# A change to a kernel

A Trainium2 kernel in Tile for eight cores. Each change is traced through the code before it is run; then its result is given, and at the end why.

## The inputs

From the reference program:

~~~python
D_MODEL = 1024
BATCH = 1
SEQ = 2048
DEPTH = 1
D_MIX = D_MODEL
D_CONV = D_MIX // 2
CONV_GROUPS = 8
CONV_WIDTH = 3
D_DELTA = D_MIX - D_CONV
DN_HEADS = 4
DN_HEAD_DIM = D_DELTA // DN_HEADS
DN_CONV_WIDTH = 4
DN_CHUNK = 64
N_GROUPS = 4
EXPERTS_PER_GROUP = 8
N_EXPERTS = N_GROUPS * EXPERTS_PER_GROUP
TOP_K = 2
D_EXPERT = D_MODEL // 4
MOE_BLOCK = 128
LN_EPS = 1e-5
RMS_EPS = 1e-6
DEEP_ALPHA = (2 * DEPTH) ** 0.25
DEEP_BETA = (8 * DEPTH) ** -0.25
IN_SPLITS = [D_CONV, D_CONV, D_CONV, 3 * D_DELTA, D_DELTA, DN_HEADS, DN_HEADS]
D_IN = sum(IN_SPLITS)
kernel_name = "hymba_conv_gdn_hiermoe_deepnorm_adaln"
_drawn_inputs = setup_float32
def setup_float32(seed: int = 0) -> dict:
    key = jax.random.key(0)
    ks = jax.random.split(key, 24)
    f32 = jnp.float32
    nrm = lambda k, shape, s: jax.random.normal(k, shape, f32) * s
    dt = jnp.exp(jax.random.uniform(ks[10], (DEPTH, DN_HEADS), f32, math.log(1e-3), math.log(1e-1)))
    return {
        "x": nrm(ks[0], (BATCH, SEQ, D_MODEL), 1.0),
        "c": nrm(ks[1], (BATCH, D_MODEL), 1.0),
        "w_ada": nrm(ks[2], (DEPTH, D_MODEL, 6 * D_MODEL), D_MODEL ** -0.5),
        "b_ada": nrm(ks[3], (DEPTH, 6 * D_MODEL), 0.01),
        "w_in": nrm(ks[4], (DEPTH, D_MODEL, D_IN), D_MODEL ** -0.5),
        "conv_w": nrm(ks[5], (DEPTH, CONV_WIDTH, D_CONV), CONV_WIDTH ** -0.5),
        "conv_norm_w": 1.0 + nrm(ks[6], (DEPTH, D_CONV), 0.01),
        "dn_conv_w": nrm(ks[7], (DEPTH, DN_CONV_WIDTH, 3 * D_DELTA), DN_CONV_WIDTH ** -0.5),
        "dn_A_log": jnp.log(jax.random.uniform(ks[8], (DEPTH, DN_HEADS), f32, 1.0, 16.0)),
        "dn_dt_bias": dt + jnp.log(-jnp.expm1(-dt)),
        "dn_norm_w": 1.0 + nrm(ks[9], (DEPTH, DN_HEAD_DIM), 0.01),
        "w_out": nrm(ks[11], (DEPTH, D_MIX, D_MODEL), D_MIX ** -0.5 * DEEP_BETA),
        "ln1_g": 1.0 + nrm(ks[12], (DEPTH, D_MODEL), 0.01),
        "ln1_b": nrm(ks[13], (DEPTH, D_MODEL), 0.01),
        "w_grp": nrm(ks[14], (DEPTH, D_MODEL, N_GROUPS), D_MODEL ** -0.5),
        "b_grp": nrm(ks[15], (DEPTH, N_GROUPS), 0.01),
        "w_exp": nrm(ks[16], (DEPTH, D_MODEL, N_EXPERTS), D_MODEL ** -0.5),
        "b_exp": nrm(ks[17], (DEPTH, N_EXPERTS), 0.01),
        "w_gate": nrm(ks[18], (DEPTH, N_EXPERTS, D_MODEL, D_EXPERT), D_MODEL ** -0.5),
        "w_up": nrm(ks[19], (DEPTH, N_EXPERTS, D_MODEL, D_EXPERT), D_MODEL ** -0.5),
        "w_down": nrm(ks[20], (DEPTH, N_EXPERTS, D_EXPERT, D_MODEL), D_EXPERT ** -0.5 * DEEP_BETA),
        "ln2_g": 1.0 + nrm(ks[21], (DEPTH, D_MODEL), 0.01),
        "ln2_b": nrm(ks[22], (DEPTH, D_MODEL), 0.01),
    }
def setup_float32(seed=0):
    import zlib
    import numpy as np
    out = dict(_drawn_inputs(seed))
    spreads = {}
    factors = {'b_ada': 3.171,
     'conv_norm_w': 8.0,
     'dn_norm_w': 8.0,
     'ln1_g': 3.837,
     'ln1_b': 3.66,
     'b_grp': 33.462,
     'b_exp': 8.0,
     'ln2_g': 30.684,
     'ln2_b': 31.103}
    for name, (base, spread) in spreads.items():
        noise = np.random.default_rng([zlib.crc32(name.encode()), seed]).standard_normal(out[name].shape)
        drawn = base * np.exp(spread * noise) if base else spread * noise
        out[name] = __import__('jax').numpy.asarray(drawn.astype(out[name].dtype))
    for name, factor in factors.items():
        out[name] = (out[name] * factor).astype(out[name].dtype)
    return out
def setup_inputs():
    return {k: jnp.asarray(v).astype(jnp.bfloat16) for k, v in setup_float32(0).items()}
~~~

## The kernel

This version passes the check below. Parts that the changes do not touch are left out, as marked.

~~~python
import numpy as np
from concourse import mybir
import concourse.bass as bass
from concourse.libnrt import CoreAddress, get_dma_mask_from_physical, logical_to_physical_core_id
F32, F16, BF, FR = mybir.dt.float32, mybir.dt.float16, mybir.dt.bfloat16, mybir.dt.float32r
ALU, ACT = mybir.AluOpType, mybir.ActivationFunctionType
G8 = [list(range(8))]
CAP = 48
ALPHA = 2.0 ** 0.25
LN_EPS, RMS_EPS = 1e-5, 1e-6
def input_shard_spec():
    return {}
def const_tables():
# ... lines 14 to 16 left out
    for lv in range(7):
        b = 1 << lv
# ... lines 19 to 23 left out
def kernel(tc, ins, outs):
# ... lines 25 to 30 left out
    V, S, G, T = nc.vector, nc.scalar, nc.gpsimd, nc.tensor
    def mm(o, l, r, start=True, stop=True):
        return T.matmul(o, l, r, start=start, stop=stop)
    def rsqrt(o, i, eps, tmp, scale=1.0):
        S.activation(tmp, i, ACT.Ln, bias=eps, scale=scale)
        S.activation(o, tmp, ACT.Exp, scale=-0.5)
    def silu(o, p, th, pc):
        V.tensor_scalar(pc, p, -40.0, None, ALU.max)
        S.activation(th, pc, ACT.Exp, scale=-1.0)
        S.activation(th, th, ACT.Ln, bias=1.0)
        S.activation(th, th, ACT.Exp, scale=-1.0)
        V.tensor_tensor(o, th, pc, ALU.mult)
    from contextlib import ExitStack
    top = ExitStack()
    with top:
        per = top.enter_context(tc.sbuf_pool(name="persist", bufs=1))
        S.preload_act_table_set("natural_log_exp_and_others")
        epst = per.tile([128, 3], F32, name="epst")
        V.memset(epst[:, 2:3], LN_EPS / ALPHA ** 2)
        V.memset(epst[:, 0:1], RMS_EPS)
        V.memset(epst[:, 1:2], LN_EPS)
        pid = nc.sync.partition_id()
        K16 = per.tile([128, 11 * 128 + CAP], F16, name="K16")
        K32 = per.tile([128, 256], F32, name="K32")
        ident, triu = K16[:, 0:128], K16[:, 128:256]
        blk64 = K16[:, 9 * 128:1280]
        ident32, triu32 = K32[:, 0:128], K32[:, 128:256]
        identb = per.tile([128, 128], BF, name="identb")
        ones32 = per.tile([128, 128], F32, name="ones32")
        onesb = per.tile([128, 128], FR, name="onesb")
        modT = per.tile([128, 8, 6], F32, name="modT")
        modT48 = modT[:].rearrange("p r i -> p (r i)")
        prm = per.tile([128, 128], F32, name="prm")
        prmB = per.tile([128, 37], F32, name="prmB")
        xt = per.tile([128, 2, 1024], BF, name="xt")
        wo16 = per.tile([128, 8, 1024], F16, name="wo16", tag="wo16")
# ... lines 67 to 77 stand in the diff
            browA = p1.tile([2, 128], BF, name="browA")
            browB = p1.tile([4, 128], BF, name="browB")
            wadaA = p1.tile([128, 8, 256], BF, name="wadaA", tag="hT")
            wadaB = p1.tile([128, 8, 512], BF, name="wadaB", tag="vkuw")
            xh = p1.tile([3, 1024], BF, name="xh", tag="Lm")
            wz = p1.tile([128, 8, 520], BF, name="wz")
            alog = p1.tile([128, 2, 4], BF, name="alog")
            hm = p1.tile([128, 1], F32, name="hm")
            nc.sync.dma_start(out=crow[:], in_=ins["c"][0].rearrange("(k p) -> k p", p=128))
            nc.sync.dma_start(out=K16[:, 0:256], in_=c16[:, 0:256])
            wav = ins["w_ada"][0].rearrange("(k p) n -> p k n", p=128)
            nc.sync.dma_start(out=wadaA[:], in_=wav[:, :, bass.ds(pid * 256, 256)])
            nc.sync.dma_start(out=browA[:], in_=ins["b_ada"][0, bass.ds(pid * 256, 256)].rearrange("(k p) -> k p", p=128))
            rows = 0
            prow_at = {}
            for nm, r in (("conv_w", 12), ("dn_conv_w", 48)):
                ap = ins[nm][0].rearrange("t (m p) -> (t m) p", p=128)
# ... lines 95 to 97 left out
            for c in range(2):
                nc.sync.dma_start(out=xt[:, c, :], in_=ins["x"][0, bass.ds(pid * 256 + c * 128, 128), :])
            nc.sync.dma_start(out=xh[:], in_=ins["x"][0, bass.ds((pid * 256 + 2045) % 2048, 3), :])
            nc.sync.dma_start(out=hm[:], in_=hmask[bass.ds(pid, 1), :].rearrange("o p -> p o"))
            wiv = ins["w_in"][0].rearrange("(k p) n -> p k n", p=128)
# ... lines 103 to 112 left out
            for i, nm in enumerate(("dn_A_log", "dn_dt_bias")):
                nc.sync.dma_start(out=alog[:, i, :], in_=ins[nm][0:1, :].to_broadcast([128, 4]))
            V.memset(ones32[:], 1.0)
            V.tensor_copy(onesb[:], ones32[:])
            V.tensor_copy(identb[:], ident)
# ... lines 118 to 122 left out
            silu(cs[:, 0], pc[:, 0:8], cs[:, 0], cs[:, 1])
            V.tensor_copy(cT[:], cs[:, 0])
            V.tensor_tensor(cl[:], cs[:, 0], cT[:], ALU.subtract)
            pm = ps()
            mm(pm[:, 0:2], browA[:], identb[0:2, 0:2], True, False)
            for kk in range(8):
                for i in range(2):
                    mm(pm[:, i:i + 1], wadaA[:, kk, i * 128:(i + 1) * 128], cT[:, kk:kk + 1], False, False)
                    mm(pm[:, i:i + 1], wadaA[:, kk, i * 128:(i + 1) * 128], cl[:, kk:kk + 1], False, kk == 7 and i == 1)
            mymod = p1.tile([128, 6], F32, name="mymod")
            modA = per.tile([128, 8, 2], F32, name="modA")
            modB = per.tile([128, 8, 4], F32, name="modB")
            V.tensor_copy(mymod[:, 0:2], pm[:, 0:2])
# ... lines 136 to 140 left out
            V.tensor_copy(modT48[:, 0:16], mA)
# ... lines 142 to 144 left out
            load_win(1536, 2048)
            nc.sync.dma_start(out=K32[:], in_=c32[:, :])
            nc.sync.dma_start(out=K16[:, 256:], in_=c16[:, 256:])
            for q, nm in enumerate(("ln1_g", "ln1_b", "ln2_g", "ln2_b")):
                nc.sync.dma_start(out=prowB[8 * q:8 * q + 8, :], in_=ins[nm][0].rearrange("(m p) -> m p", p=128))
            nc.sync.dma_start(out=prowB[32:36, :], in_=ins["conv_norm_w"][0].rearrange("(m p) -> m p", p=128))
            nc.sync.dma_start(out=prowB[36:37, :], in_=ins["dn_norm_w"][0].rearrange("(m p) -> m p", p=128))
            load_win(2560, 3072)
            nc.sync.dma_start(out=wadaB[:], in_=wav[:, :, bass.ds(2048 + pid * 512, 512)])
            nc.sync.dma_start(out=browB[:], in_=ins["b_ada"][0, bass.ds(2048 + pid * 512, 512)].rearrange("(k p) -> k p", p=128))
            load_win(512, 768)
# ... lines 156 to 161 stand in the diff
            mm(pp[:, 0:rows], prow[0:rows, :], identb[0:rows, 0:rows])
            V.tensor_copy(prm[:, 0:rows], pp[:, 0:rows])
            at = prow_at
            diag = p1.tile([128, 60, 128], BF, name="diag")
            for n in [12 + t * 12 + m for m in (4, 5, 6, 7, 0, 1, 2, 3, 8, 9, 10, 11) for t in range(4)] + list(range(12)):
                if n < 12 or (n - 12) % 12 >= 8:
                    G.tensor_scalar_mul(diag[:, n, :], identb[:], prm[:, n:n + 1])
                elif n % 2:
                    V.tensor_scalar(diag[:, n, :], identb[:], prm[:, n:n + 1], None, ALU.mult)
                else:
                    S.activation(diag[:, n, :], identb[:], ACT.Copy, scale=prm[:, n:n + 1])
            hT = p1.tile([128, 8, 260], F16, name="hT", tag="hT")
            s1p = p1.tile([128, 8], F32, name="s1p")
            V.tensor_scalar_add(s1p[:], modT48[:, 8:16], 1.0)
            pxh = ps(BF, 1024)
            for k in range(8):
                T.transpose(pxh[:, 4 * k:4 * k + 3], xh[:, k * 128:(k + 1) * 128], identb[0:3, 0:3])
            px = []
            for q in range(2):
                p = pf(BF, 1024)
                for k in range(4):
                    for c in range(2):
                        T.transpose(p[:, k * 256 + c * 128:k * 256 + c * 128 + 128], xt[:, c, (q * 4 + k) * 128:(q * 4 + k + 1) * 128], identb[:])
# ... lines 185 to 187 left out
            V.tensor_tensor(hh[:, :, 0:3], pxh_v, s1p[:].unsqueeze(2).to_broadcast([128, 8, 3]), ALU.mult)
            V.tensor_tensor(hh[:, :, 0:3], hh[:, :, 0:3], modT48[:, 0:8].unsqueeze(2).to_broadcast([128, 8, 3]), ALU.add)
            V.tensor_scalar_mul(hT[:, :, 1:4], hh[:, :, 0:3], hm[:, 0:1])
            for k in range(8):
                src = px[k // 4][:, (k % 4) * 256:(k % 4) * 256 + 256]
                if k % 3 == 2:
                    S.activation(hT[:, k, 4:260], src, ACT.Identity, bias=modT48[:, k:k + 1], scale=s1p[:, k:k + 1])
                else:
                    V.tensor_scalar(hT[:, k, 4:260], src, s1p[:, k:k + 1], modT48[:, k:k + 1], ALU.mult, ALU.add)
# ... lines 197 to 215 left out
            def gates1():
                V.tensor_copy(dtb[:], alog[:, 1, :])
                V.tensor_tensor(sa[:], ba[:, :, 4:8], dtb[:].unsqueeze(1).to_broadcast([128, 2, 4]), ALU.add)
# ... lines 219 to 224 left out
                V.scalar_tensor_tensor(sg[:], sg[:], -1.0, aexp[:].unsqueeze(1).to_broadcast([128, 2, 4]), ALU.mult, ALU.mult)
# ... lines 226 to 241 left out
            def decays(hp):
                pr = ps()
                dec = wk.tile([128, 2, 2, 128], F32, name="dec", tag="th")
                decT = wk.tile([128, 2, 2, 128], F32, name="decT", tag="th")
                for h2 in range(2):
                    h = hp * 2 + h2
                    for c in range(2):
                        mm(pr[:, (h2 * 2 + c) * 128:(h2 * 2 + c + 1) * 128], sg[:, c, h:h + 1].to_broadcast([128, 128]), triu32)
# ... lines 250 to 259 left out
                V.tensor_tensor(decT16[:, sl].rearrange("p h c t -> p (h c) t"), decT16[:, sl].rearrange("p h c t -> p (h c) t"),
                                triu.unsqueeze(1).to_broadcast([128, 4, 128]), ALU.mult)
# ... lines 262 to 265 left out
            def proj(col0, hp):
                raw = wk.tile([128, 2, 260], F16, name="raw", bufs=4)
                for i in range(2):
                    p = ps()
                    inproj(p[:, 0:259], col0 + (hp * 2 + i) * 128)
                    S.copy(raw[:, i, 1:260], p[:, 0:259])
                raws[col0, hp] = raw
            def taps(col0, dw0, dst, hp):
                raw = raws[col0, hp]
                pcv = ps()
                for i in range(2):
                    m = hp * 2 + i
                    for tap in range(4):
                        mm(pcv[:, i * 256:i * 256 + 256], diag[:, 12 + tap * 12 + dw0 + m, :], raw[:, i, 1 + tap:257 + tap], tap == 0, tap == 3)
                th = wk.tile([128, 512], F32, name="th", tag="th")
                pc = wk.tile([128, 512], F32, name="pc", tag="th")
                silu(dst[:, hp * 2:hp * 2 + 2].rearrange("p h t -> p (h t)"), pcv[:], th[:], pc[:])
            qT = p1.tile([128, 4, 256], F16, name="qT")
            kT = p1.tile([128, 4, 256], F16, name="kT")
            vT = p1.tile([128, 4, 256], F16, name="vT")
            def l2n(dst, hp, cst):
                f = dst[:, hp * 2:hp * 2 + 2].rearrange("p h t -> p (h t)")
                sq = wk.tile([128, 512], FR, name="sq")
                V.tensor_tensor(sq[:], f, f, ALU.mult)
                p = ps()
                mm(p[:], onesb[:], sq[:])
                rs = wk.tile([128, 512], F32, name="rs", tag="th")
                lt = wk.tile([128, 512], F32, name="lt", tag="th")
                rsqrt(rs[:], p[:], epst[:, 0:1], lt[:])
                V.scalar_tensor_tensor(f, f, cst, rs[:], ALU.mult, ALU.mult)
# ... lines 296 to 311 left out
            def prep_vk(hp):
                pv = ps(F16, 1024)
                for i in range(4):
                    h, c = hp * 2 + i // 2, i % 2
                    T.transpose(pv[:, i * 128:i * 128 + 128], vT[:, h, c * 128:c * 128 + 128], ident)
# ... lines 317 to 324 left out
            def prep_qk(hp):
                p = ps()
                for i in range(4):
                    h, c = hp * 2 + i // 2, i % 2
                    mm(p[:, i * 128:i * 128 + 128], kT[:, h, c * 128:c * 128 + 128], qT[:, h, c * 128:c * 128 + 128])
                V.tensor_tensor(qkT[:, hp * 4:hp * 4 + 4].rearrange("p a b -> p (a b)"), p[:], flat(decT16, hp), ALU.mult)
            wexp = [None] * 4
            zz = p1.tile([128, 4, 256], F32, name="zz")
            G2, B2 = per.tile([128, 8], F32, name="G2"), per.tile([128, 8], F32, name="B2")
            wrg = per.tile([128, 8, 36], F32, name="wrg")
            rbias = per.tile([128, 36], F32, name="rbias")
            def ginproj(o, col):
                w, q = wcol(col)
                for k in range(8):
                    mm(o, w[:, k, q:q + 128], hT[:, k, 1:260], k == 0, k == 7)
                    if k % 4 == 3:
                        yield
            def load_expert(j):
                wexp[j] = per.tile([128, 6144], BF, name=f"wexp{j}", tag=f"wt{j}")
# ... lines 344 to 360 stand in the diff
                pm = pf()
                mm(pm[:, 0:4], browB[:], identb[0:4, 0:4], True, False)
                for kk in range(8):
# ... lines 364 to 433 stand in the diff
                for k in range(8):
# ... lines 435 to 472 stand in the diff
                    next(fl, None)
            K0, Q0, V0 = 2048, 1536, 2560
            proj(K0, 0)
            proj(K0, 1)
            taps(K0, 4, kT, 0)
            taps(K0, 4, kT, 1)
            ba_mm()
            gates1()
            fill(4)
            l2n(kT, 0, 1.0)
            l2n(kT, 1, 1.0)
            gates2()
# ... lines 485 to 508 stand in the diff
                    if lv == 0:
                        Un = wk.tile([128, 4, 128], F16, name=f"U{hp}", bufs=2)
                        Tn = wk.tile([128, 4, 128], F16, name=f"T{hp}", bufs=2)
                        V.tensor_tensor(Un[:], pz[:].rearrange("p (a b) -> p a b", a=4), idb, ALU.add)
                        V.tensor_tensor(Tn[:], Lb[:], idb, ALU.add)
                        Tc[hp], Uc[hp] = Tn, Un
                    else:
                        Z = wk.tile([128, 4, 128], F16, name="Z", bufs=3)
                        S.copy(Z[:].rearrange("p a b -> p (a b)"), pz[:])
                        Zs.append(Z)
                if lv == 0:
                    later[0]()
                    continue
                fill(1)
                for hp in range(2):
                    Z = Zs[hp]
                    Un = wk.tile([128, 4, 128], F16, name=f"U{hp}", bufs=2)
                    Tn = wk.tile([128, 4, 128], F16, name=f"T{hp}", bufs=2) if lv < 6 else None
# ... lines 527 to 530 left out
                    if lv < 6:
# ... lines 532 to 537 left out
                        if hp:
                            S.copy(Tn[:].rearrange("p a b -> p (a b)"), pt[:])
# ... lines 540 to 542 left out
                later[lv]()
                fill(1)
            for hp in range(2):
                for q in range(2):
# ... lines 547 to 549 left out
                    (S.copy if q else V.tensor_copy)(uw[:, hp * 4 + q * 2:hp * 4 + q * 2 + 2].rearrange("p a b -> p (a b)"), p[:])
# ... lines 551 to 553 left out
            for hp in range(2):
# ... lines 555 to 560 left out
                for i in range(4):
# ... lines 562 to 566 left out
                    S.copy(Bm[:, u], b[:, o:o + 128])
                    if c == 0:
                        V.scalar_tensor_tensor(A0[:, h], ident, eend[:, c, h:h + 1], b[:, o + 128:o + 256], ALU.mult, ALU.subtract)
            ex = p1.tile([128, 4, 2, 192], F16, name="ex")
            exr = p1.tile([128, 8, 192], F16, name="exr")
            Ssc = p1.tile([128, 8, 64], F16, name="Ssc")
            Sin = p1.tile([128, 2, 4, 128], F16, name="Sin", tag="decT16")
            S0 = p1.tile([128, 8, 64], F16, name="S0")
            pA, pB = ps(), ps()
            for h in range(4):
                mm(pA[:, h * 128:h * 128 + 128], A0[:, h], AT[:, h * 2 + 1])
                o = pB[:, h * 128:h * 128 + 128]
                mm(o, AT[:, h * 2 + 1], Bm[:, h * 2], True, False)
                mm(o, ident, Bm[:, h * 2 + 1], False, True)
# ... lines 581 to 588 stand in the diff
            GT = p1.tile([128, 8, 128], F16, name="GT")
            qd = p1.tile([128, 4, 256], F16, name="qd", tag="Lm")
            V.tensor_tensor(qd[:], qT[:], erow[:], ALU.mult)
            for hp in range(2):
                p = ps()
                for i in range(4):
# ... lines 595 to 601 stand in the diff
                p = ps()
                mm(p[:, 0:64], exr[:, r, 0:128], Ssc[:, r])
                V.tensor_tensor(Ssc[:, r + 1], p[:, 0:64], exr[:, r, 128:192], ALU.add)
                fill(1)
            with tc.collective(replica_groups=G8, shared_outs=[S0[:]], sems=1) as cc:
                inc = cc.remote_dma_broadcast_einops(S0[:], Ssc[:], remote_sem=cc.sems[0], rearrange="R p S t -> S p R t")
                cc.wait_inc(cc.sems[0], inc, acquire=[S0[:]])
            fill(100)
            load_expert(2)
            load_expert(3)
            S.copy(Sin[:, 0].rearrange("p h t -> p (h t)"), S0[:].rearrange("p r t -> p (r t)"))
# ... lines 613 to 617 left out
            S.copy(Sin[:, 1].rearrange("p h t -> p (h t)"), p[:])
            ones128 = p1.tile([128, 128], FR, name="ones128")
            V.tensor_scalar_mul(ones128[:], ones32[:], 1.0 / 128.0)
            def o_out(hp):
# ... lines 622 to 628 left out
                sq = wk.tile([128, 512], FR, name="sq")
                S.activation(sq[:], po[:], ACT.Square)
                p = ps()
                mm(p[:], ones128[:], sq[:])
                rs = wk.tile([128, 512], F32, name="rs32", tag="th")
                lt = wk.tile([128, 512], F32, name="lt", tag="th")
                rsqrt(rs[:], p[:], epst[:, 0:1], lt[:])
                t1 = wk.tile([128, 512], F32, name="t1", tag="th")
                V.scalar_tensor_tensor(t1[:], po[:], prmB[:, 36:37], rs[:], ALU.mult, ALU.mult)
                V.tensor_tensor(yT[:, 4 + hp * 2:6 + hp * 2].rearrange("p h t -> p (h t)"), t1[:], zz[:, hp * 2:hp * 2 + 2].rearrange("p h t -> p (h t)"), ALU.mult)
            for hp in range(2):
                o_out(hp)
        moe(tc, nc, ins, out, per, mm, locals())
# ... lines 642 to 655 stand in the diff
            return psp.tile([128, 512], F32, name=f"pq{i}", tag=f"pq{i}", bufs=1)
        n16 = p1.tile([128, 2, 1024], F16, name="n16")
# ... lines 658 to 670 stand in the diff
            st = wk.tile([128, 2, 6], F32, name="st")
            for hf in range(2):
                V.bn_stats(st[:, hf], pm[hf][:])
            mv = wk.tile([128, 2], F32, name="mv")
            V.bn_aggr(mv[:], st[:].rearrange("p a b -> p (a b)"))
            rstd = wk.tile([128, 1], F32, name="rstd")
            rsqrt(rstd[:], mv[:, 1:2], epst[:, 2:3], rstd[:])
            nmr = wk.tile([128, 1], F32, name="nmr")
            V.scalar_tensor_tensor(nmr[:], mv[:, 0:1], -1.0, rstd[:], ALU.mult, ALU.mult)
            n32 = wk.tile([128, 1024], F32, name="n32", tag="t", bufs=2)
            V.tensor_scalar(n32[:, 0:512], pm[0][:], mv[:, 0:1], rstd[:, 0:1], ALU.subtract, ALU.mult)
            S.activation(n32[:, 512:1024], pm[1][:], ACT.Identity, bias=nmr[:, 0:1], scale=rstd[:, 0:1])
            nT = nTs[:, c]
            for q in range(2):
                pt = ps()
                for k in range(4):
                    T.transpose(pt[:, k * 128:k * 128 + 128], n32[:, (q * 4 + k) * 128:(q * 4 + k) * 128 + 128], ident32)
                (S.copy if q else V.tensor_copy)(nT[:, 4 * q:4 * q + 4].rearrange("p k t -> p (k t)"), pt[:])
            G.tensor_copy(n16[:, c], n32[:])
        plT = ps()
        for k in range(8):
            for c in range(2):
                mm(plT[0:36, c * 128:c * 128 + 128], wrg[:, k], nTs[:, c, k], k == 0 and c == 0, k == 7 and c == 1)
# ... lines 694 to 696 left out
        for c in range(2):
            T.transpose(pl[:, c * 36:c * 36 + 36], lT[:, c * 128:c * 128 + 128], ident32[0:36, 0:36])
        lo = p1.tile([128, 2, 36], F32, name="lo")
        V.tensor_tensor(lo[:], pl[:, 0:72].rearrange("p (c e) -> p c e", c=2), rbias[:].unsqueeze(1).to_broadcast([128, 2, 36]), ALU.add)
# ... lines 701 to 703 left out
        V.tensor_tensor(dg[:], lo[:, :, 0:4], gm[:].unsqueeze(2).to_broadcast([128, 2, 4]), ALU.subtract)
# ... lines 705 to 709 left out
        V.tensor_tensor(lm[:], lo[:, :, 4:36].rearrange("p c (g e) -> p c g e", g=4), pen[:].unsqueeze(3).to_broadcast([128, 2, 4, 8]), ALU.add)
# ... lines 711 to 714 left out
        V.tensor_tensor(msk[:], lmf, m8[:, :, 1:2].to_broadcast([128, 2, 32]), ALU.is_ge)
# ... lines 716 to 726 left out
        yra = per.tile([128, 2, IT, 1024], F16, name="yra", tag="wo16")
# ... lines 728 to 732 left out
        rowsb = p1.tile([128, 2, 1024], BF, name="rowsb")
# ... lines 734 to 736 left out
        def dispatch(j):
            V.tensor_tensor(OH[j], posv[:, :, j:j + 1].to_broadcast([128, 16, CAP]), iota.unsqueeze(1).to_broadcast([128, 16, CAP]), ALU.is_equal)
            sx = wk.tile([128, 8, 8, CAP], F16, name="sx")
            for k in range(8):
# ... lines 741 to 744 left out
                if k % 2:
                    S.activation(sx[:, :, k, :], pv, ACT.Identity, bias=B2[:, k:k + 1], scale=G2[:, k:k + 1])
                else:
                    V.tensor_scalar(sx[:, :, k, :], pv, G2[:, k:k + 1], B2[:, k:k + 1], ALU.mult, ALU.add)
# ... lines 749 to 751 left out
        def expert(j):
            hid = wk.tile([128, 2, IT, 8, 16], F16, name="hid")
            for f in range(2):
                pg, pu = ps(), ps()
                for k in range(8):
                    mm(pg[:, 0:NS], wexp[j][:, k * 256 + f * 128:k * 256 + f * 128 + 128], rx[j][:, :, k, :], k == 0, k == 7)
                for k in range(8):
                    mm(pu[:, 0:NS], wexp[j][:, 2048 + k * 256 + f * 128:2048 + k * 256 + f * 128 + 128], rx[j][:, :, k, :], k == 0, k == 7)
                th = wk.tile([128, NS], F32, name="th2")
                pcl = wk.tile([128, NS], F16, name="pcl")
                silu(th[:], pg[:, 0:NS], th[:], pcl[:])
                V.tensor_tensor(hid[:, f].rearrange("p i s a -> p s i a"), th[:].rearrange("p (s i a) -> p s i a", s=8, i=IT), pu[:, 0:NS].rearrange("p (s i a) -> p s i a", s=8, i=IT), ALU.mult)
            return hid
        def down(j, hid):
            ys = wk.tile([128, IT, 1024], F16, name="ys")
            for i in range(IT):
                for hf in range(2):
                    p = ps()
                    for f in range(2):
                        mm(p[:], hid[:, f, i].rearrange("p s a -> p (s a)"), wexp[j][:, 4096 + f * 1024 + hf * 512:4096 + f * 1024 + hf * 512 + 512], f == 0, f == 1)
                    (S.copy if hf else V.tensor_copy)(ys[:, i, hf * 512:hf * 512 + 512], p[:])
# ... lines 773 to 775 left out
        def gates():
# ... lines 777 to 785 left out
            V.tensor_tensor(de[:], lmf, m8[:, :, 0:1].to_broadcast([128, 2, 32]), ALU.subtract)
            S.activation(de[:], de[:], ACT.Exp)
            V.tensor_tensor(gts[:], msk[:], d2[:].unsqueeze(2).to_broadcast([128, 2, 32]), ALU.mult)
# ... lines 789 to 796 left out
        def ptgate(j):
            gtv = gts[:].rearrange("p c (s j) -> p (c s) j", j=4)
            GO = wk.tile([128, IT, 16, 16], F16, name="GO")
            for i in range(IT):
                G.tensor_tensor(GO[:, i], OH[j][:, :, i * 16:i * 16 + 16], gtv[:, :, j:j + 1].to_broadcast([128, 16, 16]), ALU.mult)
# ... lines 802 to 805 left out
            S.copy(PT[:, j].rearrange("p i t -> p (i t)"), pt[:, 0:IT * 256])
        def rows():
            vec = p1.tile([128, 5, 8], F16, name="vec")
            V.tensor_scalar_mul(vec[:, 0], prmB[:, 0:8], ALPHA)
            V.tensor_scalar_mul(vec[:, 1], prmB[:, 8:16], ALPHA)
            V.tensor_copy(vec[:, 2], modT48[:, 40:48])
            V.tensor_copy(vec[:, 3], prmB[:, 16:24])
            V.tensor_copy(vec[:, 4], prmB[:, 24:32])
            for j in range(5):
                for hf in range(2):
                    p = ps()
                    for k in range(4):
                        mm(p[:, k * 128:k * 128 + 128], vec[:, j, hf * 4 + k:hf * 4 + k + 1].to_broadcast([128, 128]), ident)
                    S.copy((rowt[:, j] if j < 3 else rowsb[:, j - 3])[:, hf * 512:hf * 512 + 512], p[:])
# ... lines 820 to 822 left out
        pacc = [pq(i) for i in range(4)]
        def combine(j, cs):
            for c in cs:
                for hf in range(2):
                    for i in range(IT):
                        mm(pacc[c * 2 + hf][:], PT[:, j, i, c * 128:c * 128 + 128], yr[j][:, i, hf * 512:hf * 512 + 512], j + i == 0, j == 3 and i == IT - 1)
# ... lines 829 to 848 left out
        with tc.If(nov > 0):
            hT2 = p1.tile([128, 8, 256], F16, name="hT2", tag="OH")
            for k in range(8):
                V.tensor_scalar(hT2[:, k].rearrange("p (c t) -> p c t", c=2), nTs[:, :, k, :], G2[:, k:k + 1], B2[:, k:k + 1], ALU.mult, ALU.add)
            with tc.For_i(0, 32, 1) as e:
# ... lines 854 to 860 left out
                for f in range(2):
# ... lines 862 to 866 left out
                    th = wk.tile([128, NS], F32, name="th2")
# ... lines 868 to 918 left out
~~~

## The check

Each version is built for the chip and then run in the instruction-level simulator with its race detector on. The run must end, and the outputs must be finite and agree with the reference within bounds. A version can fail by a data race, a semaphore race, a deadlock, NaN or inf, wrong values, a read of memory that it has not written, or a refusal by the build. The simulator fills memory that was never written with NaN and refuses most reads of bytes that still belong to an earlier tile. Tile gives a tile its slot at its first write; tiles of one tag take their slots in the order in which the code first writes them, while other ready work may be reordered; a deadlock over slots is found when the kernel is built.

## Change 1, to the kernel above

~~~diff
--- before.py
+++ after.py
@@ -67,11 +67,18 @@
         wt = [per.tile([128, 6144], BF, name=f"wt{g}", tag=f"wt{g}") for g in range(4)]
         wr = per.tile([128, 8, 36], BF, name="wr")
         yT = per.tile([128, 8, 256], F16, name="yT")
-        with tc.manual_schedule(engines={mybir.EngineType.SP, mybir.EngineType.PE}), tc.sbuf_pool(name="ph1", bufs=1) as p1, tc.sbuf_pool(name="wk", bufs=2) as wk, tc.psum_pool(name="ps", bufs=1) as psp:
+        psp = top.enter_context(tc.psum_pool(name="ps", bufs=1))
+        pmx = []
+        with tc.manual_schedule(engines={mybir.EngineType.SP, mybir.EngineType.PE, mybir.EngineType.Pool}), tc.sbuf_pool(name="ph1", bufs=1) as p1, tc.sbuf_pool(name="wk", bufs=2) as wk:
+            cnt = [0, 0, 5]
             def ps(dt=F32, n=512):
-                return psp.tile([128, n], dt, name="ps", tag="ps", bufs=5)
+                cnt[0] += 1
+                if cnt[0] % cnt[2] == 4:
+                    return psp.tile([128, n], dt, name="ps", tag="pq3", bufs=1)
+                return psp.tile([128, n], dt, name="ps", tag="ps", bufs=4)
             def pf(dt=F32, n=512):
-                return psp.tile([128, n], dt, name="pf", tag="pf", bufs=3)
+                cnt[1] += 1
+                return psp.tile([128, n], dt, name="pf", tag=f"pq{cnt[1] % 3}", bufs=1)
             prow = p1.tile([128, 128], BF, name="prow")
             prowB = p1.tile([37, 128], BF, name="prowB")
             crow = p1.tile([8, 128], BF, name="crow")
@@ -156,6 +163,9 @@
             load_win(768, 1024)
             load_win(1024, 1536)
             load_win(0, 512)
+            brb = p1.tile([1, 36], BF, name="brb")
+            nc.sync.dma_start(out=brb[:, 0:4], in_=ins["b_grp"][0:1, :])
+            nc.sync.dma_start(out=brb[:, 4:36], in_=ins["b_exp"][0:1, :])
             nc.sync.dma_start(out=wr[:, :, 0:4], in_=ins["w_grp"][0].rearrange("(k p) n -> p k n", p=128))
             nc.sync.dma_start(out=wr[:, :, 4:36], in_=ins["w_exp"][0].rearrange("(k p) n -> p k n", p=128))
             pp = ps()
@@ -344,17 +354,13 @@
                 for w, nm in enumerate(("w_gate", "w_up", "w_down")):
                     nc.sync.dma_start(out=wexp[j][:, w * 2048:w * 2048 + 2048].rearrange("p (k n) -> p k n", k=2 if w == 2 else 8),
                                       in_=ins[nm][0, bass.ds(pid * 4 + j, 1)].rearrange("o (k p) n -> p (o k) n", p=128))
-            def filler():
-                for m in range(2):
-                    pz = pf()
-                    yield from ginproj(pz[:, 0:259], 3072 + m * 128)
-                    th = wk.tile([128, 512], F32, name="thz")
-                    silu(zz[:, m, :], pz[:, 3:259], th[:, 0:256], th[:, 256:512])
-                for m in range(2, 4):
-                    pz = pf()
-                    yield from ginproj(pz[:, 0:259], 3072 + m * 128)
-                    th = wk.tile([128, 512], F32, name="thz")
-                    silu(zz[:, m, :], pz[:, 3:259], th[:, 0:256], th[:, 256:512])
+            y1s = {}
+            def zblock(m):
+                pz = pf()
+                yield from ginproj(pz[:, 0:259], 3072 + m * 128)
+                th = wk.tile([128, 512], F32, name="thz")
+                silu(zz[:, m, :], pz[:, 3:259], th[:, 0:256], th[:, 256:512])
+            def modB_send():
                 ppB = pf()
                 mm(ppB[:, 0:37], prowB[:], identb[0:37, 0:37])
                 V.tensor_copy(prmB[:], ppB[:, 0:37])
@@ -364,70 +370,37 @@
                     for i in range(4):
                         mm(pm[:, i:i + 1], wadaB[:, kk, i * 128:(i + 1) * 128], cT[:, kk:kk + 1], False, False)
                         mm(pm[:, i:i + 1], wadaB[:, kk, i * 128:(i + 1) * 128], cl[:, kk:kk + 1], False, kk == 7 and i == 3)
-                yield
                 V.tensor_copy(mymod[:, 2:6], pm[:, 0:4])
                 with tc.collective(replica_groups=G8, shared_outs=[modB[:]], sems=1) as cc:
                     inc = cc.remote_dma_broadcast_einops(modB[:], mymod[:, 2:6], remote_sem=cc.sems[0], repeat="R p f -> S p R f")
                     cc.wait_inc(cc.sems[0], inc, acquire=[modB[:]])
+            g1r = p1.tile([128, 1024], F32, name="g1r")
+            blkb = p1.tile([128, 128], FR, name="blkb")
+            wr32 = p1.tile([128, 8, 36], F32, name="wr32")
+            def modB_use():
                 V.tensor_copy(modT48[:, 16:48], mB)
+                g1v = per.tile([128, 8], F32, name="g1v")
+                V.tensor_scalar_mul(g1v[:], modT48[:, 16:24], 1.0 / ALPHA)
+                for hf in range(2):
+                    p = pf()
+                    for k in range(4):
+                        mm(p[:, k * 128:k * 128 + 128], g1v[:, hf * 4 + k:hf * 4 + k + 1].to_broadcast([128, 128]), ident32)
+                    S.copy(g1r[:, hf * 512:hf * 512 + 512], p[:])
+                    yield
                 lg, lb = prmB[:, 0:8], prmB[:, 8:16]
                 s2p = per.tile([128, 8], F32, name="s2p")
                 V.tensor_scalar_add(s2p[:], modT48[:, 32:40], 1.0)
                 V.tensor_tensor(G2[:], lg, s2p[:], ALU.mult)
                 V.tensor_tensor(B2[:], lb, s2p[:], ALU.mult)
                 V.tensor_tensor(B2[:], B2[:], modT48[:, 24:32], ALU.add)
-                yield
-                blkb = p1.tile([128, 128], FR, name="blkb")
                 V.tensor_copy(blkb[:], blk64)
-                for mp in (0,):
-                    y1 = wk.tile([128, 2, 256], F32, name="y1")
-                    for i in range(2):
-                        m = mp * 2 + i
-                        pC, pU = pf(), pf()
-                        yield from ginproj(pC[:, 0:259], 512 + m * 128)
-                        csb = wk.tile([128, 260], F32, name="csb")
-                        S.copy(csb[:, 1:260], pC[:, 0:259])
-                        yield from ginproj(pU[:, 0:259], 1024 + m * 128)
-                        tcu = wk.tile([128, 260], F16, name="tcu")
-                        V.tensor_tensor(tcu[:, 1:260], csb[:, 1:260], pU[:, 0:259], ALU.mult)
-                        pBg = pf()
-                        yield from ginproj(pBg[:, 0:259], m * 128)
-                        bsb = wk.tile([128, 256], F32, name="bsb")
-                        S.copy(bsb[:], pBg[:, 3:259])
-                        pcv = pf()
-                        for tap in range(3):
-                            mm(pcv[:, 0:256], diag[:, tap * 4 + m, :], tcu[:, 2 + tap:258 + tap], tap == 0, tap == 2)
-                        V.tensor_tensor(y1[:, i, :], bsb[:], pcv[:, 0:256], ALU.mult)
-                        yield
-                    sq = wk.tile([128, 512], FR, name="sq")
-                    y1f = y1[:].rearrange("p a b -> p (a b)")
-                    S.activation(sq[:], y1f, ACT.Square)
-                    p = pf()
-                    mm(p[:], blkb[:], sq[:])
-                    rs = wk.tile([128, 512], F32, name="rsc", tag="thz")
-                    lt = wk.tile([128, 512], F32, name="ltc", tag="thz")
-                    rsqrt(rs[:], p[:], epst[:, 0:1], lt[:])
-                    for i in range(2):
-                        m = mp * 2 + i
-                        V.scalar_tensor_tensor(yT[:, m, :], y1[:, i, :], prmB[:, 32 + m:33 + m], rs[:, i * 256:i * 256 + 256], ALU.mult, ALU.mult)
-                g1v = per.tile([128, 8], F32, name="g1v")
-                V.tensor_scalar_mul(g1v[:], modT48[:, 16:24], 1.0 / ALPHA)
-                g1r = p1.tile([128, 1024], F32, name="g1r")
-                for hf in range(2):
-                    p = pf()
-                    for k in range(4):
-                        mm(p[:, k * 128:k * 128 + 128], g1v[:, hf * 4 + k:hf * 4 + k + 1].to_broadcast([128, 128]), ident32)
-                    S.copy(g1r[:, hf * 512:hf * 512 + 512], p[:])
-                for k in range(8):
-                    w_out = wk.tile([128, 1024], BF, name="w_out")
-                    nc.sync.dma_start(out=w_out[:], in_=ins["w_out"][0, k * 128:k * 128 + 128])
-                    G.tensor_tensor(wo16[:, k], w_out[:], g1r[:], ALU.mult)
-                wr32 = p1.tile([128, 8, 36], F32, name="wr32")
+            def fold(k):
+                w_out = wk.tile([128, 1024], BF, name="w_out")
+                nc.sync.dma_start(out=w_out[:], in_=ins["w_out"][0, k * 128:k * 128 + 128])
+                G.tensor_tensor(wo16[:, k], w_out[:], g1r[:], ALU.mult)
+            def router_w():
                 V.tensor_copy(wr32[:], wr[:])
                 V.tensor_tensor(wrg[:], wr32[:], G2[:].unsqueeze(2).to_broadcast([128, 8, 36]), ALU.mult)
-                brb = p1.tile([1, 36], BF, name="brb")
-                nc.sync.dma_start(out=brb[:, 0:4], in_=ins["b_grp"][0:1, :])
-                nc.sync.dma_start(out=brb[:, 4:36], in_=ins["b_exp"][0:1, :])
                 br32 = p1.tile([1, 36], F32, name="br32")
                 V.tensor_copy(br32[:], brb[:])
                 pb = pf()
@@ -435,38 +408,75 @@
                     mm(pb[:, 0:36], B2[:, k:k + 1].to_broadcast([128, 128]), wr32[:, k], k == 0, False)
                 mm(pb[:, 0:36], ones32[0:1, :], br32[:], False, True)
                 V.tensor_copy(rbias[:], pb[:, 0:36])
+            def convblock(m):
+                i = m % 2
+                if i == 0:
+                    y1s[m // 2] = wk.tile([128, 2, 256], F32, name="y1")
+                y1 = y1s[m // 2]
+                pC, pU = pf(), pf()
+                yield from ginproj(pC[:, 0:259], 512 + m * 128)
+                csb = wk.tile([128, 260], F32, name="csb")
+                S.copy(csb[:, 1:260], pC[:, 0:259])
+                yield from ginproj(pU[:, 0:259], 1024 + m * 128)
+                tcu = wk.tile([128, 260], F16, name="tcu")
+                V.tensor_tensor(tcu[:, 1:260], csb[:, 1:260], pU[:, 0:259], ALU.mult)
+                pBg = pf()
+                yield from ginproj(pBg[:, 0:259], m * 128)
+                bsb = wk.tile([128, 256], F32, name="bsb")
+                S.copy(bsb[:], pBg[:, 3:259])
+                pcv = pf()
+                for tap in range(3):
+                    mm(pcv[:, 0:256], diag[:, tap * 4 + m, :], tcu[:, 2 + tap:258 + tap], tap == 0, tap == 2)
+                V.tensor_tensor(y1[:, i, :], bsb[:], pcv[:, 0:256], ALU.mult)
                 yield
-                for mp in (1,):
-                    y1 = wk.tile([128, 2, 256], F32, name="y1")
-                    for i in range(2):
-                        m = mp * 2 + i
-                        pC, pU = pf(), pf()
-                        yield from ginproj(pC[:, 0:259], 512 + m * 128)
-                        csb = wk.tile([128, 260], F32, name="csb")
-                        S.copy(csb[:, 1:260], pC[:, 0:259])
-                        yield from ginproj(pU[:, 0:259], 1024 + m * 128)
-                        tcu = wk.tile([128, 260], F16, name="tcu")
-                        V.tensor_tensor(tcu[:, 1:260], csb[:, 1:260], pU[:, 0:259], ALU.mult)
-                        pBg = pf()
-                        yield from ginproj(pBg[:, 0:259], m * 128)
-                        bsb = wk.tile([128, 256], F32, name="bsb")
-                        S.copy(bsb[:], pBg[:, 3:259])
-                        pcv = pf()
-                        for tap in range(3):
-                            mm(pcv[:, 0:256], diag[:, tap * 4 + m, :], tcu[:, 2 + tap:258 + tap], tap == 0, tap == 2)
-                        V.tensor_tensor(y1[:, i, :], bsb[:], pcv[:, 0:256], ALU.mult)
+            def convnorm(mp):
+                y1 = y1s[mp]
+                sq = wk.tile([128, 512], FR, name="sq")
+                y1f = y1[:].rearrange("p a b -> p (a b)")
+                S.activation(sq[:], y1f, ACT.Square)
+                p = pf()
+                mm(p[:], blkb[:], sq[:])
+                rs = wk.tile([128, 512], F32, name="rsc", tag="thz")
+                lt = wk.tile([128, 512], F32, name="ltc", tag="thz")
+                rsqrt(rs[:], p[:], epst[:, 0:1], lt[:])
+                for i in range(2):
+                    m = mp * 2 + i
+                    V.scalar_tensor_tensor(yT[:, m, :], y1[:, i, :], prmB[:, 32 + m:33 + m], rs[:, i * 256:i * 256 + 256], ALU.mult, ALU.mult)
+            def outproj_conv():
+                cnt[2] = 10 ** 9
+                cnt[0] = 0
+                pmx.extend(psp.tile([128, 512], F32, name=f"pq{i}", tag=f"pq{i}", bufs=1) for i in range(4))
+                for c in range(2):
+                    for hf in range(2):
+                        mm(pmx[c * 2 + hf][:], identb[:], xt[:, c, hf * 512:hf * 512 + 512], True, False)
+                yield
+                for ks in ((0, 1), (2, 3)):
+                    for c in range(2):
+                        for k in ks:
+                            for hf in range(2):
+                                mm(pmx[c * 2 + hf][:], yT[:, k, c * 128:c * 128 + 128], wo16[:, k, hf * 512:hf * 512 + 512], False, False)
+                            yield
+            def filler():
+                yield from zblock(0)
+                yield from zblock(1)
+                modB_send()
+                yield
+                yield from zblock(2)
+                yield from zblock(3)
+                yield from modB_use()
+                ks = iter(range(8))
+                for m in range(4):
+                    for _ in convblock(m):
+                        k = next(ks, None)
+                        if k is not None:
+                            fold(k)
                         yield
-                    sq = wk.tile([128, 512], FR, name="sq")
-                    y1f = y1[:].rearrange("p a b -> p (a b)")
-                    S.activation(sq[:], y1f, ACT.Square)
-                    p = pf()
-                    mm(p[:], blkb[:], sq[:])
-                    rs = wk.tile([128, 512], F32, name="rsc", tag="thz")
-                    lt = wk.tile([128, 512], F32, name="ltc", tag="thz")
-                    rsqrt(rs[:], p[:], epst[:, 0:1], lt[:])
-                    for i in range(2):
-                        m = mp * 2 + i
-                        V.scalar_tensor_tensor(yT[:, m, :], y1[:, i, :], prmB[:, 32 + m:33 + m], rs[:, i * 256:i * 256 + 256], ALU.mult, ALU.mult)
+                    if m == 1:
+                        router_w()
+                        yield
+                    if m % 2:
+                        convnorm(m // 2)
+                yield from outproj_conv()
             fl = filler()
             def fill(n):
                 for _ in range(n):
@@ -485,24 +495,35 @@
             proj(Q0, 0)
             decays(0)
             kk(0)
+            fill(1)
             proj(Q0, 1)
             decays(1)
             kk(1)
             taps(Q0, 0, qT, 0)
             taps(Q0, 0, qT, 1)
             proj(V0, 0)
-            later = [lambda: proj(V0, 1), lambda: (taps(V0, 8, vT, 0), taps(V0, 8, vT, 1)), lambda: (l2n(qT, 0, 128.0 ** -0.5), l2n(qT, 1, 128.0 ** -0.5)),
+            load_expert(0)
+            later = [lambda: (proj(V0, 1), load_expert(1)), lambda: (taps(V0, 8, vT, 0), taps(V0, 8, vT, 1)), lambda: (l2n(qT, 0, 128.0 ** -0.5), l2n(qT, 1, 128.0 ** -0.5)),
                      lambda: fill(2), lambda: (prep_vk(0), prep_vk(1)), lambda: (prep_qk(0), prep_qk(1)), lambda: None]
             Tc = [None, None]
             Uc = [None, None]
             idb = ident.unsqueeze(1).to_broadcast([128, 4, 128])
-            for lv in range(7):
-                pzs, Zs = [], []
+            Lbs = {}
+            def mask_l(lv):
                 for hp in range(2):
                     Lb = wk.tile([128, 4, 128], F16, name="Lb", bufs=6)
                     mk = K16[:, (2 + lv) * 128:(3 + lv) * 128].unsqueeze(1).to_broadcast([128, 4, 128])
                     eng = V if lv < 2 else G
                     eng.tensor_tensor(Lb[:], u3(Lm, hp), mk, ALU.mult)
+                    Lbs[lv, hp] = Lb
+            mask_l(0)
+            mask_l(1)
+            for lv in range(7):
+                pzs, Zs = [], []
+                if lv < 5:
+                    mask_l(lv + 2)
+                for hp in range(2):
+                    Lb = Lbs[lv, hp]
                     pz = ps()
                     for i in range(4):
                         mm(pz[:, i * 128:i * 128 + 128], Lb[:, i], ident if lv == 0 else Uc[hp][:, i])
@@ -581,8 +602,6 @@
             V.tensor_copy(ex[:, :, 0, 0:128], pA[:].rearrange("p (h t) -> p h t", h=4))
             S.copy(ex[:, :, 1, 0:128], pA[:].rearrange("p (h t) -> p h t", h=4))
             V.tensor_copy(ex[:, :, :, 128:192], pB[:].rearrange("p (h a t) -> p h a t", h=4, a=2))
-            load_expert(0)
-            load_expert(1)
             with tc.collective(replica_groups=G8, shared_outs=[exr[:]], sems=1) as cc:
                 inc = cc.remote_dma_broadcast_einops(exr[:], ex[:].rearrange("p h a t -> p (h a) t"), remote_sem=cc.sems[0], rearrange="R p S t -> S p R t")
                 cc.wait_inc(cc.sems[0], inc, acquire=[exr[:]])
@@ -595,7 +614,7 @@
                     u = hp * 4 + i
                     mm(p[:, i * 128:i * 128 + 128], uw[:, u, 128:256], qkT[:, u, :])
                 V.tensor_tensor(GT[:, hp * 4:hp * 4 + 4].rearrange("p a b -> p (a b)"), qd[:, hp * 2:hp * 2 + 2].rearrange("p h t -> p (h t)"), p[:], ALU.subtract)
-            fill(8)
+            fill(10)
             V.memset(Ssc[:, 0], 0.0)
             V.tensor_copy(Ssc[:, 1], exr[:, 0, 128:192])
             for r in range(1, 7):
@@ -642,14 +661,14 @@
 def moe(tc, nc, ins, out, per, mm, E):
     V, S, G, T = nc.vector, nc.scalar, nc.gpsimd, nc.tensor
     yT, wo16, xt, prmB, modT48, rsqrt, silu, epst, ident, ident32, identb, ones32 = [E[n] for n in ("yT", "wo16", "xt", "prmB", "modT48", "rsqrt", "silu", "epst", "ident", "ident32", "identb", "ones32")]
-    G2, B2, wrg, rbias, wexp, K16 = [E[n] for n in ("G2", "B2", "wrg", "rbias", "wexp", "K16")]
+    G2, B2, wrg, rbias, wexp, K16, pmx, psp = [E[n] for n in ("G2", "B2", "wrg", "rbias", "wexp", "K16", "pmx", "psp")]
     iota = K16[:, 1280:1280 + CAP]
     ones16 = K16[:, 1280 + CAP:1408 + CAP]
     triu = K16[:, 128:256]
     IT = CAP // 16
     NS = 8 * CAP
     AX = mybir.AxisListType
-    with tc.manual_schedule(engines={mybir.EngineType.PE}), tc.sbuf_pool(name="m1", bufs=1) as p1, tc.sbuf_pool(name="mw", bufs=2) as wk, tc.psum_pool(name="pm", bufs=1) as psp:
+    with tc.manual_schedule(engines={mybir.EngineType.PE}), tc.sbuf_pool(name="m1", bufs=1) as p1, tc.sbuf_pool(name="mw", bufs=2) as wk:
         def ps(dt=F32, n=512):
             return psp.tile([128, n], dt, name="ps", tag="ps", bufs=4)
         def pq(i):
@@ -658,13 +677,10 @@
         nTs = p1.tile([128, 2, 8, 128], F32, name="nTs")
         gts = p1.tile([128, 2, 32], F32, name="gts")
         msk = p1.tile([128, 2, 32], F16, name="msk")
-        pmx = [pq(i) for i in range(4)]
         for c in range(2):
-            for k in range(8):
+            for k in range(4, 8):
                 for hf in range(2):
-                    mm(pmx[c * 2 + hf][:], yT[:, k, c * 128:c * 128 + 128], wo16[:, k, hf * 512:hf * 512 + 512], k == 0, False)
-            for hf in range(2):
-                mm(pmx[c * 2 + hf][:], identb[:], xt[:, c, hf * 512:hf * 512 + 512], False, True)
+                    mm(pmx[c * 2 + hf][:], yT[:, k, c * 128:c * 128 + 128], wo16[:, k, hf * 512:hf * 512 + 512], False, k == 7)
         n32s = []
         for c in range(2):
             pm = pmx[c * 2:c * 2 + 2]
~~~

### Trace

1. Hunks in order.
 - (a) `psp` moves to `top`. `ps()` gets a counter sending some calls to tag `pq3`, the rest to tag `ps` with bufs=4. `pf()` cycles `pq0..pq2`. `Pool` joins the manual engines.
 - (b) The `brb` tile and its two DMAs move earlier.
 - (c) The filler is split into `zblock`, `modB_send`, `modB_use`, `fold`, `router_w`, `convblock`, `convnorm` and `outproj_conv`. The last allocates `pmx` on `pq0..pq3`.
 - (d) `load_expert(0)` and `(1)` move earlier (tags `wt0`, `wt1`). `mask_l` builds `Lb` two levels ahead (bufs=6). One `fill(1)` is added.
 - (e) The old `load_expert` calls go; `fill(8)` becomes `fill(10)`.
 - (f) `moe` takes `pmx` and `psp` from the kernel, adds only k=4..7 and drops its own PSUM pool.

2. PSUM space. Tag `ps` has 4 slots and `pq0..pq3` one each, all of 2 KiB: `[128, 512]` F32, or 1024 BF/F16. That is 8 banks of 8. In `moe`, `ps` also asks for 4 and `pq(i)` for the same four tags. The total fits.

3. Early `pf()` rotation. `cnt[1]` is incremented first, so the tags run pq1, pq2, pq0. `px` holds two of them at once, as two of three. In `convblock`, `pC, pU, pBg, pcv` are four successive tiles; `pcv` takes the tag of `pC`, whose last reader is `S.copy(csb[:, 1:260], pC[:, 0:259])`, written earlier. No cycle arises there.

4. Early `ps()` rotation. With `cnt[2]` at 5, calls 4, 9, 14 and so on take `pq3`. `pf` never names `pq3` in this phase, so four slots plus one serve as five did. The ladder holds two `pz`, evacuated before the next pair. This part closes.

5. `mask_l`. Before the loop levels 0 and 1 take 4 slots of `Lb`, and lv=0 writes level 2, making 6. At lv=1 level 3 reuses level 0's pair, whose printed readers (the `pz` matmuls and `Tn`) come earlier. At lv=4 level 6 reuses level 3's pair, read at lv=3. The `lv < 5` guard stops at level 6, whose mask is `K16[:, 1024:1152]`, inside the loaded table. Every `Lbs[lv, hp]` exists before it is looked up.

6. Is `load_expert(0)` too early for the columns in `wt0`? `wcol` and `load_win` are left out. The boundary at 768 and the old order (experts 2 and 3 only after `fill(100)`) fit q/k/v columns 1536..3071 in `wt0` and `wt1`. Then 1536..2303 is last read by projections before `load_expert(0)`, and 2304..3071 by `proj(V0, 1)`, just before `load_expert(1)`. The printed lines give no contrary evidence; the mapping itself is unseen.

7. New names. `brb` is written by SP DMAs before `br32` copies it. `g1r` is written in `modB_use` before any `fold`. `wr32` and `blkb` are written by `router_w` and `modB_use` before `convnorm` and the bias matmuls. `convblock` yields 7 times per block, 28 in all, so all eight `fold(k)` calls run in the first two blocks. `wo16[:, 0:4]` and `yT` 0..3 therefore precede `outproj_conv`. `fold` on GpSimd reads SBUF only, so the PSUM ban does not apply.

8. Accumulation in `pmx`. The identity matmul starts each bank, k=0..3 follow with start False, and `moe` adds 4..7 with stop at k=7. The four groups lie in four banks, so by the Trainium skill's PSUM page no `first_mm` clears another group's bits. The sum is the same up to order.

9. When does `outproj_conv` begin? Trips before it: z0 and z1 give 4, the send 1, z2 and z3 give 4, `modB_use` 2, the conv blocks 28, the router 1; total 40. Printed fills before `fill(100)`: 4 + 1 + 12 in the ladder + 2 from `later[3]` + 10 + 6 in the ring = 35. Unless omitted lines fill more, it starts inside `fill(100)`, which finishes it in any case.

10. Which tag does `ps()` take afterwards? The generator runs `cnt[2] = 10 ** 9` and `cnt[0] = 0`, then allocates `pmx` on `pq0..pq3` and writes all four. The aim looks like keeping `ps()` off `pq3`. The test is still `cnt[0] % cnt[2] == 4`. From zero, calls 1, 2 and 3 give 1, 2, 3 and take tag `ps`. Call 4 gives 4 % 10**9 = 4, which is true, so it returns a tile with `tag="pq3", bufs=1`.

11. Are there four calls? After `fill(100)`: the `p` copied into `Sin[:, 1]` needs a fresh tile (its making is left out), `o_out(0)` has `po` and the printed `p = ps()`, and `o_out(1)` has both again. That is five if `po` comes from `ps()`, and the fourth is `po` of hp=1. If `po` came from `pf()` it would land on one of `pq0..pq2`, also held by `pmx`. Had the generator started during the ring, the loop's own `p = ps()` would only bring the fourth call sooner.

12. Who frees `pq3`? `pmx[3]` (c=1, hf=1) is still accessed in `moe` by the matmuls for k=4..7 and by the layer norm's `V.bn_stats(st[:, hf], pm[hf][:])`. Those matmuls read `yT[:, 4..7]`, and `yT[:, 6:8]` is written by `o_out(1)` from that same `po`. So the write of `po` waits for the slot, the slot waits for the `moe` accessors, and those wait for `po`. The `moe` matmuls for k=6 and 7 read what comes from `po`, so they cannot pass the `po` matmuls. The cycle holds on every schedule.

13. Remaining places. The `moe` code allocates `pacc` on `pq(i)` after `pmx` is consumed, so nothing is added there. Pool in manual order puts `fold` and the masks in code order; their inputs come from earlier code, and no separate cycle shows.

14. Weighing: the certain fault is the counter reset, which sends the fourth later `ps()` to a bank that `pmx` holds until after its own consumer. Slot deadlocks are found at build, before any values exist. The forecast is a deadlock over `pq3`.

Verdict before the run: it deadlocks (chance of passing: 4 in 100).

### Result

The version deadlocked.

~~~text
concourse.bass_interp.DeadlockException: Deadlock detected!
Tile ps_1657 (needed by I-1658, InstMatmult from kernel.py::33) is waiting for a slot of tag 'pq3' of pool 'ps' (bufs=1); all of that tag's slots are held by pq3_1595.
If the tiles on a line above must be live at the same time, raise bufs= for their tag or give some of them another tag.
Core 0, ins I-1659, InstMatmult from kernel.py::33 deadlocked waiting for instruction I-1658, InstMatmult from kernel.py::33 to start in instruction I-1659
Core 0, ins I-1660, InstMatmult from kernel.py::33 deadlocked waiting for instruction I-1659, InstMatmult from kernel.py::33 to start in instruction I-1660
Core 0, ins I-1664, InstMatmult from kernel.py::33 deadlocked waiting for instruction I-1659, InstMatmult from concourse/kernels/
~~~

## Trying a fix

Step 10 found it: `ps_1657` is the fourth `ps()` after `cnt[0] = 0`, and `pq3_1595` is `pmx[3]`, still awaited by `moe`. The repair must keep later `ps()` calls off `pq3`; dropping the reset leaves the counter beyond 4, and `cnt[2] = 10 ** 9` then works.

~~~diff
--- before.py
+++ after.py
@@ -445,5 +445,4 @@
             def outproj_conv():
                 cnt[2] = 10 ** 9
-                cnt[0] = 0
                 pmx.extend(psp.tile([128, 512], F32, name=f"pq{i}", tag=f"pq{i}", bufs=1) for i in range(4))
                 for c in range(2):
~~~

Well over four `ps()` calls precede `outproj_conv`, so the remainder by 10 ** 9 is the growing counter itself and never 4 again. Later calls use the four slots of tag `ps`; at most two tiles look live together there. PSUM stays at eight banks. The left-out lines remain a risk: a `pf()` behind `po`, or a late reader of the window weights in `wt0` or `wt1`, could hide a second fault. Chance of passing: 84 in 100.

The patched version passed the check.

The pass confirms that removing `cnt[0] = 0` ends the deadlock over `pq3`; the patched version was not run on a chip. The patch cures the fault for the check and keeps every other line of the change; the fourth call now shares the four slots of tag `ps`. That the left-out lines hold no `pf()` behind `po` was a guess, and the pass bears it out, since nothing there deadlocks. No other printed place needs mending.

## Why change 1 failed

A slot is freed only after its tile's last accessor; the rule comes from the message and the code's order. Here the last reader is the `S.activation` that reads `pm[1][:]` in `moe`, behind matmuls that wait for `yT[:, 6:8]`, which is written from the waiting `po`. Before the change `ps()` had five slots of its own, and `moe` took the accumulators from its own pool after the first pool had closed, so no `ps()` tile could wait on them.

On a chip. The build stops while the instructions are being ordered, so no program exists and nothing reaches a chip.

The trace in hindsight. Steps 10 and 12 decided it, and what they say of the counter and of the holder's readers in `moe` holds. The 40 trips of step 9 and the 35 printed fills recount correctly. Step 11 rested on left-out lines: where `po` and the `Sin[:, 1]` tile come from. Step 12 took over `po` as that call; its data cycle through `yT[:, 6:8]` closes the loop. Step 6 guessed the mapping of `wt0` and `wt1`; the patched version keeps those lines, so the check found no fault there. The same holds for the mask, accumulation and rotation doubts of steps 3, 5 and 8.

To carry over. When a change shares a one-slot PSUM tag between a rotating allocator and a long-lived accumulator, evaluate the switch-off expression for the first few calls after the switch: a huge modulus with a counter reset to 0 still hits the chosen remainder once.
